# A change to a kernel

A Trainium2 kernel in raw Bass. Each change is traced through the code before it is run; then its result is given, and at the end why.

## The inputs

From the reference program:

~~~python
D_MODEL = 1024
BATCH = 1
SEQ = 256
DEPTH = 1
CHUNK = 64
ATT_HEADS = 8
HEAD_DIM = 64
ATT_WIDTH = ATT_HEADS * HEAD_DIM
LRU_WIDTH = D_MODEL - ATT_WIDTH
LRU_BLOCKS = 8
LRU_BLOCK_DIM = LRU_WIDTH // LRU_BLOCKS
CONV_WIDTH = 4
LRU_C = 8.0
Q_BLOCK = 128
N_GROUPS = 4
EXPERTS_PER_GROUP = 8
TOP_K_INNER = 2
D_EXPERT = 256
RMS_EPS = 1e-6
IN_SIZES = (ATT_WIDTH, ATT_WIDTH, ATT_WIDTH, ATT_HEADS, LRU_WIDTH, LRU_WIDTH)
IN_COLS = sum(IN_SIZES)
DEPTH_2 = 4
N_MIXERS = 3
D_FF = 2816
NORM_EPS = 1e-6
HALF_STEP = 0.5
ML_HEADS = 4
ML_DQK = D_MODEL // 8
ML_DV = D_MODEL // 4
ML_CHUNK = 64
ML_CONV = 4
ML_GATE_CAP = 15.0
ML_IN = 2 * ML_HEADS * ML_DQK + 2 * ML_HEADS * ML_DV + 2 * ML_HEADS
RW_HEAD = 64
RW_HEADS = D_MODEL // RW_HEAD
RW_LORA_W = 64
RW_LORA_A = 64
RW_LORA_G = 128
RW_LN_EPS = 64e-5
RT_HEADS = 4
RT_DK = D_MODEL // RT_HEADS
RT_DV = 2 * RT_DK
RT_CHUNK = 128
RT_ROPE_BASE = 10000.0
RT_IN = 2 * RT_HEADS * RT_DK + 2 * RT_HEADS * RT_DV
F32 = jnp.float32
def setup_inputs(seed=0):
    out = dict(first_inputs(seed))
    for name, value in second_inputs(seed + 1).items():
        if name != "x":
            out[name + "_2"] = value
    return out
def setup_inputs(seed=0):
    import zlib
    import numpy as np
    out = dict(_drawn_inputs(seed))
    spreads = {}
    factors = {'b_a': 8.0, 'b_x': 4.278, 'b_group': 2.821}
    for name, (base, spread) in spreads.items():
        noise = np.random.default_rng([zlib.crc32(name.encode()), seed]).standard_normal(out[name].shape)
        drawn = base * np.exp(spread * noise) if base else spread * noise
        out[name] = jnp.asarray(drawn.astype(out[name].dtype))
    for name, factor in factors.items():
        out[name] = (out[name] * factor).astype(out[name].dtype)
    return out
~~~

## The kernel

This version passes the check below. Parts that the changes do not touch are left out, as marked.

~~~python
from contextlib import ExitStack
import concourse.bass as bass
import numpy as np
from concourse import mybir
F32, F32R, I32 = mybir.dt.float32, mybir.dt.float32r, mybir.dt.int32
ACT, ALU = mybir.ActivationFunctionType, mybir.AluOpType
AX = mybir.AxisListType.X
P, T, D = 128, 256, 1024
KT, TT = D // P, T // P
RING, BANKS = 3, 4
PW = 256
EPS = 1e-6
# ... lines 13 to 16 left out
GROUPS, PER_GROUP = 4, 8
# ... lines 18 to 22 left out
RW_HEADS, RW_N, RW_CHUNK = 16, 64, 64
# ... lines 24 to 27 left out
                     ("w0", 8), ("a0", 8), ("k_k", 8), ("k_a", 8), ("r_k", 8), ("ln_g", 8), ("ln_b", 8), ("final", 8)):
    VEC[_name] = (_at, _rows)
    _at += _rows
VEC_ROWS = _at
VEC_TILES = -(-VEC_ROWS // P)
CON = {}
# ... lines 34 to 40 stand in the diff
CON_COLS = _at
def shape_constants():
    c = np.zeros((P, CON_COLS), np.float32)
    s, t = np.arange(P)[:, None], np.arange(P)[None, :]
    def put(name, value):
        c[:, CON[name][0]:CON[name][0] + CON[name][1]] = value
    s2, t2 = s % RW_CHUNK, t[:, 0:RW_CHUNK]
    put("ident", s == t)
    put("tri", s <= t)
    put("ones", 1.0)
    put("neg_qk", np.where(t <= s, 0.0, -1e30))
    put("neg_st", np.where(s <= t, 0.0, -1e30))
    put("strict", s2 < t2)
    put("incl", s2 <= t2)
    put("ident2", s2 == t2)
# ... lines 56 to 62 stand in the diff
    exponent = np.linspace(0.0, 1.0, RT_DK // 2, dtype=np.float32)
    put("freq", (np.float32(1.0) / (np.float32(10000.0) ** exponent))[:, None])
    put("rev4", (4.0 - np.arange(4))[None, :])
    put("rev8", (8.0 - np.arange(8))[None, :])
    put("quarter", np.pi / 2)
    put("slot", t + 1.0)
    return c
def decay_constants():
    log_gamma = np.log((1.0 - 2.0 ** (-5.0 - np.arange(RT_HEADS, dtype=np.float32))).astype(np.float32))
    diff = np.arange(T)[None, :] - np.arange(P)[:, None]
    d = [np.where(diff >= 0, np.exp(g * np.maximum(diff, 0)), 0.0) for g in log_gamma]
# ... lines 74 to 91 left out
        self.end = "load"
# ... lines 93 to 99 left out
        if self.end in ("plain", "norm"):
# ... lines 101 to 106 left out
        self.end = "ready"
# ... lines 108 to 112 left out
        self.end, self.times, self.late, self.home = kind, times, [self.p - 2, self.p - 1], home
# ... lines 114 to 121 left out
def block_kernel(nc, d, out, consts, decays):
    ctx = ExitStack()
    with ctx:
        def sem(name):
            return ctx.enter_context(nc.semaphore(name))
        base = nc.sbuf_base
# ... lines 128 to 133 left out
        X = sb("X", [P, TT, D])
# ... lines 135 to 179 left out
        bank = [ctx.enter_context(nc.psum_tensor(f"bank{i}", [P, 512], F32)) for i in range(BANKS)]
        acc = [ctx.enter_context(nc.psum_tensor(f"acc{i}", [P, 512], F32)) for i in range(BANKS)]
# ... lines 182 to 225 left out
        def C(name, rows=P):
            a, n = CON[name]
            return con[0:rows, a:a + n]
# ... lines 229 to 231 left out
        ident = C("ident")
# ... lines 233 to 241 left out
        def row_view(slot, rows=P, tiles=2):
            return raw[0:rows, slot, 0:tiles * D].rearrange("p (k c) -> p k c", c=D)
        def act_split(act, slot, loads, used, size=KT * PW, rows=P):
# ... lines 245 to 247 left out
            act.activation(w_hi[0:rows, slot, 0:size], raw[0:rows, slot, 0:size], ACT.Copy).then_inc(hi_made, 1)
# ... lines 249 to 266 left out
        def wait_evacuated(eng, n):
            eng.wait_ge(evacuated[n % BANKS], n // BANKS + 1)
# ... lines 269 to 281 left out
        def pe_wide(pe, b, slot, m):
            def product(k, low):
# ... lines 284 to 292 left out
        def pe_columns_tok(pe, b, slot, hi=act_hi, lo=act_lo):
            for t in range(TT):
                for k in range(KT):
                    w, tok = slice(k * PW, k * PW + PW), slice(t * P, t * P + P)
# ... lines 297 to 299 left out
        def pe_narrow_half(pe, n, t, a, cols, wait=None):
            for k in range(KT):
                if wait:
                    wait(k)
                tok = slice(t * P, t * P + P)
# ... lines 305 to 313 left out
        def pe_rows(pe, slot, k0, start, hi=mix_hi, lo=mix_lo):
            for k in range(2):
                for t in range(TT):
                    for half in range(2):
                        w, tok = slice(k * D + half * 512, k * D + half * 512 + 512), slice(t * P, t * P + P)
# ... lines 319 to 321 left out
        def pe_last_rows(pe, panels, ready, between=None):
            for t in range(TT):
                tok = slice(t * P, t * P + P)
# ... lines 325 to 345 left out
        def pe_project(pe, c, panels, columns, first=0, **more):
# ... lines 347 to 358 left out
        def act_high(act, c, t, scale, dst=act_hi):
# ... lines 360 to 369 left out
        def act_cross(act, c, g=None, dst=act_hi, low=True, late=True, between=None, home=None, deferred=False):
# ... lines 371 to 385 left out
            def spread(t):
                act.wait_ge(x_rstd, 2 * c.x_stats + t + 1)
                act.activation(diag[:, t, :], ident, ACT.Copy, scale=rstd[:, 2 + t:3 + t]).then_inc(diag_ready, 1)
# ... lines 389 to 397 left out
            if home is not None:
                q = c.late[0] + RING
                act.wait_ge(raw_loaded[q % RING], 16 * loads(q))
                act.activation(home_of(home)[0][:, :], raw[:, q % RING, :], ACT.Copy).then_inc(hi_made, 1)
# ... lines 402 to 447 left out
        def dve_lower(dve, c, t, scale):
            for j in range(KT // 2):
                dve.wait_ge(norm_hi, 8 * c.norms + 4 * t + j + 1)
                for m in range(2):
                    k, tok = 2 * j + m, slice(t * P, t * P + P)
# ... lines 453 to 575 left out
        def pe_turn(pe, c, t, low=True, quarter=None, n=None):
# ... lines 577 to 579 left out
            for k in range(KT):
                if quarter is not None and k in (0, 2):
                    pe.wait_ge(x_quarter, quarter + 2 * t + k // 2 + 1)
                if k in (4, 6):
                    if t == 0:
                        pe_result_free(pe, n + k // 2)
                    elif low:
                        pe.wait_ge(normed, 8 * (c.lows - (quarter is not None)) + k // 2 + 1)
# ... lines 588 to 601 left out
            def wait(k):
                if k % 2 == 0:
                    pe.wait_ge(normed, 8 * (c.lows - 1) + 4 * t + k // 2 + 1)
            return wait
        def pe_half(pe, b, weights, t, wait=None, between=None):
            for k in range(KT):
# ... lines 608 to 611 left out
                w, tok = slice(k * PW, k * PW + PW), slice(t * P, t * P + P)
# ... lines 613 to 615 left out
        def pe_half_part(pe, b, weights, t, low):
            for k in range(KT):
                dst, w, tok = bank[b][:, t * PW:t * PW + PW], slice(k * PW, k * PW + PW), slice(t * P, t * P + P)
# ... lines 619 to 627 left out
        def pe_cross_raw(pe, c, home):
            p, n = c.p, c.n
            first, second = (w_hi[:, p % RING, :], w_lo[:, p % RING, :]), home_of(home)
# ... lines 631 to 638 left out
            pe_half(pe, n % BANKS, first, 1, after_norm(pe, c, 1)).then_inc(tensor_done, 1)
            pe_half(pe, (n + 1) % BANKS, second, 1).then_inc(tensor_done, 1)
# ... lines 641 to 643 left out
        def pe_cross_halves(pe, c, home=None):
            p, n = c.p, c.n
            first, second = ((w_hi[:, q % RING, :], w_lo[:, q % RING, :]) for q in (p, p + 1))
            home = home if c.end == "norm" else None
            if home is not None:
                second = home_of(home)
# ... lines 650 to 670 left out
            pe_half(pe, n % BANKS, first, 1, after_norm(pe, c, 1)).then_inc(tensor_done, 1)
            pe_half(pe, (n + 1) % BANKS, second, 1).then_inc(tensor_done, 1)
# ... lines 673 to 675 left out
        def pool_load_gain(pool, c, src):
            if c.gain:
                pool.wait_ge(x_quarter, 4 * c.x)
            pool.dma_start(gain[:, :], src.partition_broadcast(P)).then_inc(gain_loaded, 16)
# ... lines 680 to 746 left out
        def act_units(act, c, units):
            p0, r0, e0 = c.p, c.n, c.e
            def cross(u, h, j, i):
                for m in range(2):
                    r = r0 + 2 + 4 * (u - 1) + 2 * j + m
                    act.wait_ge(tensor_done, 10 * i + (e0 + 2 + 5 * (u - 1) + 2 * j + m + 1))
                    act.activation(scratch[:, h, (2 * j + m) * T:(2 * j + m + 1) * T], bank[r % BANKS][:, T:2 * T],
                                   ACT.Copy).then_inc(cross_copied, 1)
# ... lines 755 to 757 left out
            def cast(u, h, i):
                act.wait_ge(product_made, 4 * i + (2 * c.silus + 2 * u))
                act.activation(mix_hi[:, 2 * h:2 * h + 2, :].rearrange("p a b -> p (a b)"), gated[:, h, :],
                               ACT.Copy).then_inc(hi_done, 1)
# ... lines 762 to 774 left out
            act.activation(tok_rows[:, :], acc[1][:, 0:T], ACT.Copy).then_inc(tok_copied, 1)
# ... lines 776 to 797 left out
        def dve_units(dve, c, units):
# ... lines 799 to 813 left out
            def product(un, h, i):
# ... lines 815 to 868 left out
        for name, (first, rows) in VEC.items():
            src = vec_src[name].rearrange("a (k p) -> (a k) p", p=P)
# ... lines 871 to 912 left out
        class Steps:
            def __init__(self, name, steps):
                self.sem, self.at, self.size, self.count = sem(name), {k: i for i, k in enumerate(steps)}, len(steps), 0
            def done(self, ins, key, rep=0):
                assert self.count == rep * self.size + self.at[key], (key, self.count)
                self.count += 1
                ins.then_inc(self.sem, 1)
            def wait(self, eng, key, rep=0):
                eng.wait_ge(self.sem, rep * self.size + self.at[key] + 1)
# ... lines 922 to 974 left out
        def pool_att(pool, c):
# ... lines 976 to 990 left out
            for m, w in ((a_bd, d["w_a"]), (x_bd, d["w_x"])):
                for h in range(2):
                    src = w[0].rearrange("(t h) i j -> h i t j", h=2)[h]
# ... lines 994 to 1013 left out
            def done(last):
                last.then_inc(tensor_done, 1)
# ... lines 1016 to 1100 left out
        def act_att(act, c):
# ... lines 1102 to 1108 left out
            def got(*key):
                act.wait_ge(tensor_done, E[key])
                return bank[N[key] % BANKS]
            def read(last, *key):
                last.then_inc(evacuated[N[key] % BANKS], 1)
# ... lines 1114 to 1220 left out
        def dve_att(dve, c):
# ... lines 1222 to 1230 left out
            def read(last, *key):
                last.then_inc(evacuated[N[key] % BANKS], 1)
# ... lines 1233 to 1409 left out
        def sp_moe(sp, c):
# ... lines 1411 to 1415 left out
            first = [sp.value_load(g_id[0:1, r:r + 1], min_val=0, max_val=GROUPS - 1) * PER_GROUP for r in range(GROUPS)]
            for (kind, u), p in MOE_PAN.items():
# ... lines 1418 to 1420 left out
                src = flat[kind][bass.ds(first[u // PER_GROUP] + u % PER_GROUP, 1)].rearrange("a p k c -> p (a k) c")
                dst = moe_slab(p).rearrange("p (k c) -> p k c", c=D if kind == "D" else PW)
                sp.dma_start(dst, src).then_inc(moe_loaded[at], 16)
        def pe_moe(pe, c):
# ... lines 1425 to 1467 left out
            for j in range(4):
                b = result("share", j)
                for h in range(2):
                    e = 2 * j + h
                    for t in range(TT):
                        last = pe.matmul(b[:, h * T + t * P:h * T + t * P + P], combine[:, t, e:e + 1].to_broadcast([P, P]),
                                         ident, start=True, stop=True)
# ... lines 1475 to 1563 left out
            def got(*key):
                act.wait_ge(tensor_done, E[key])
                return bank[N[key] % BANKS] if key in N else None
# ... lines 1567 to 1641 left out
        def dve_moe(dve, c):
# ... lines 1643 to 1657 left out
            def got(*key):
                dve.wait_ge(tensor_done, E[key])
                return bank[N[key] % BANKS] if key in N else None
            def read(last, *key):
                last.then_inc(evacuated[N[key] % BANKS], 1)
# ... lines 1663 to 1701 left out
            own(dve.scalar_tensor_tensor(g_key[:, :], b[:, 8:12], 4.0, C("rev4"), ALU.mult, ALU.add))
# ... lines 1703 to 1757 left out
            def product(u):
# ... lines 1759 to 1826 left out
        def pe_final(pe, c):
            p, n, quarter = c.p, c.n, c.quarter
            first, second = ((w_hi[:, q % RING, :], w_lo[:, q % RING, :]) for q in (p, p + 1))
# ... lines 1830 to 1877 left out
        def dve_final(dve, c):
# ... lines 1879 to 1886 left out
            def x_sum(first, t):
                dve.wait_ge(x_quarter, first + 2 * t + 2)
# ... lines 1889 to 1991 left out
        def pe_ml(pe, c, r):
# ... lines 1993 to 1997 left out
            def done(last):
                last.then_inc(tensor_done, 1)
# ... lines 2000 to 2050 left out
            one = C("ones")[:, 0:1]
# ... lines 2052 to 2077 left out
        def act_ml(act, c, r):
            act_cross(act, c, norm_col(3 * r, 2), home=ML_HOME)
            N, E = ml_places(c)
            def got(*key):
                act.wait_ge(tensor_done, E[key])
                return bank[N[key] % BANKS] if key in N else acc[key[1]]
            def read(last, *key):
                last.then_inc(evacuated[N[key] % BANKS], 1)
# ... lines 2086 to 2162 left out
        def dve_ml(dve, c, r):
# ... lines 2164 to 2168 left out
            def got(*key):
                dve.wait_ge(tensor_done, E[key])
                return bank[N[key] % BANKS] if key in N else acc[key[1]]
            def read(last, *key):
                last.then_inc(evacuated[N[key] % BANKS], 1)
# ... lines 2174 to 2176 left out
            def conv(j):
                wait_evacuated(dve, N["q", j])
                for tap in range(4):
                    for k in (2 * j, 2 * j + 1):
                        src, w = ml_in[:, k, tap:tap + T], V("ml_conv", (4 * r + tap) * 8 + k)
# ... lines 2182 to 2232 left out
            dve.nop().then_inc(evacuated[N["den",] % BANKS], 1)
# ... lines 2234 to 2239 left out
            def out(j):
# ... lines 2241 to 2247 left out
                dve.nop().then_inc(evacuated[N["turn", j] % BANKS], 1)
# ... lines 2249 to 2319 left out
        def pe_rt(pe, c):
# ... lines 2321 to 2325 left out
            def done(last):
                last.then_inc(tensor_done, 1)
# ... lines 2328 to 2341 left out
            def retained(h):
                v = slice(h * RT_DV, (h + 1) * RT_DV)
                if h < 2:
                    rt_dve.wait(pe, f"S{2 * h + 1}")
# ... lines 2346 to 2391 left out
        def act_rt(act, c):
# ... lines 2393 to 2416 left out
            def high(h):
                rt_dve.wait(act, f"mixed{h}")
                for i in range(2):
                    hi, lo, k = rt_out(4 * h + 2 * i)
                    act.activation(hi[:, k:k + 2, :], rt_g[:, 4 * h + 2 * i:4 * h + 2 * i + 2, :],
                                   ACT.Copy).then_inc(hi_done, 1)
# ... lines 2423 to 2453 left out
        def dve_rt(dve, c):
# ... lines 2455 to 2463 left out
                own(dve.tensor_scalar(rt_ang, rt_pos, C("freq"), None, ALU.mult))
# ... lines 2465 to 2496 left out
            def decayed(h):
                dve.wait_ge(tensor_done, E["S", h])
# ... lines 2499 to 2577 left out
        L, CHUNKS = RW_CHUNK, T // RW_CHUNK
        (rw_s0,) = layout("rw_low", ("s0", [P, 8, T]), at=scratch_at)
        (rw_g,) = layout("rw_gate", ("g", [P, 8, T]), at=scratch_at + 8192)
        rw_h, rw_xx, rw_r, rw_k, rw_v, rw_a, rw_w, rw_tmp, rw_end, rw_norm, rw_mean, rw_var, rw_ka = layout(
# ... lines 2582 to 2587 left out
        rw_bonus, rw_ak, rw_rb, rw_rk = layout("rwm", ("bonus", [P, 8, T]), ("ak", [P, CHUNKS, 512]),
                                               ("rb", [P, 8, T]), ("rk", [P, 8, T]), at=act_at)
        (rw_S,) = layout("rws", ("S", [P, 2, 512]), at=gain_at)
        chunked = lambda a: a[:, :, :].rearrange("p (c x) t -> p c (x t)", c=CHUNKS)
        rw_Z, rw_Y, rw_inv = chunked(rw_s0), chunked(rw_xx), chunked(rw_w)
        rw_rhs, rw_u = rw_tmp[:, 0, :], rw_tmp[:, 1, :]
# ... lines 2594 to 2596 left out
        RW_PAN = {"k": 0, "l1": 4, "l2": 5, "r": 6, "v": 10, "out": 14}
        rw_extra, rw_extra2 = sem("rw_extra_loaded"), sem("rw_extra2_loaded")
        rw_mixed, rw_mhi, rw_mlow = sem("rw_mixed"), sem("rw_mixed_high"), sem("rw_mixed_low")
        rw_lora_high, rw_lora_low = sem("rw_lora_high"), sem("rw_lora_low")
        rw_cleared = sem("rw_cleared")
# ... lines 2602 to 2622 stand in the diff
            RW_DVE += [("centre", ch - 1), ("var", ch - 1)] * (ch >= 1)
            RW_DVE += [("out", 1), ("low", 1), ("scale", 2)] if ch == 3 else [("S", ch, 0), ("S", ch, 1)]
            RW_DVE += [("scale", ch - 1)] * (1 <= ch < 3) + [("out", 0)] * (ch == 2)
# ... lines 2626 to 2636 stand in the diff
        def rw_moved(c):
            c.p += 14; c.n += len(RW_RES); c.e += len(RW_EV)
        def rw_set(x):
            return (mix_hi, mix_lo) if RW_MIXES.index(x) % 2 else (act_hi, act_lo)
        def rw_mix(x):
            return rw_a if x in "ka" else rw_s0
# ... lines 2643 to 2669 left out
        def pe_rw(pe, c):
            pe_cross(pe, c, low=False)
            N, E = rw_places(c)
            def B(*key):
                pe_result_free(pe, N[key])
                return bank[N[key] % BANKS]
            def done(last):
                last.then_inc(tensor_done, 1)
            def mix_ready(x):
                i = RW_MIXES.index(x)
                def wait(k):
                    if k % 2 == 0:
                        pe.wait_ge(rw_mlow, 4 * i + k // 2 + 1)
# ... lines 2683 to 2724 left out
            for j in range(4):
                b = B("norm", j)
                for m in range(2):
                    for t in range(TT):
                        k = 2 * j + m
                        for par in range(2):
                            last = pe.matmul(b[64 * par:64 * par + 64, m * T + t * P:m * T + t * P + P],
                                             rw_norm[:, t, 2 * k + par:2 * k + par + 1].to_broadcast([P, RW_N]), ident,
# ... lines 2733 to 2736 left out
            rw_dve.wait(pe, "prod")
            for j in range(4):
                b = B("bonus", j)
                done(pe.matmul(b[:, :], C("head_ones"), rw_s0[:, 2 * j:2 * j + 2, :].rearrange("p a t -> p (a t)"),
                               start=True, stop=True))
            def each(k0=0, k1=8):
                for k in range(k0, k1):
# ... lines 2744 to 2791 stand in the diff
                b = B("turn", *part)
                rw_dve.wait(pe, ("scale", *part))
                k0, k1 = rw_cols(part)
                for k, rows in each(k0, k1):
                    last = pe.matmul(b[rows, k * L:k * L + L], rw_Y[rows, part[0], k * L:k * L + L], ident[rows, rows],
# ... lines 2797 to 2837 stand in the diff
                rw_dve.wait(pe, ("low", 3, j // 2) if t else ("low", 1))
                for half in halves:
                    for k in range(2):
                        w = slice(k * D + half * 512, k * D + half * 512 + 512)
                        w_high, w_low = (w_hi[:, p % RING, w], w_lo[:, p % RING, w]) if j < 3 else (a[:, w] for a in home_of(RW_HOME))
                        last = split_product(pe, acc[2 * t + half][:, :], mix_hi[:, 2 * j + k, tok], mix_lo[:, 2 * j + k, tok],
# ... lines 2844 to 2847 left out
            rw_act.wait(pe, ("rhs", 3, 1))
# ... lines 2849 to 2864 left out
        def act_rw(act, c):
# ... lines 2866 to 2869 left out
            def got(*key):
                act.wait_ge(tensor_done, E[key])
                return bank[N[key] % BANKS]
            def read(last, *key):
                last.then_inc(evacuated[N[key] % BANKS], 1)
            def high(x, quarters=range(4)):
# ... lines 2876 to 2878 left out
                for q in quarters:
                    act.wait_ge(rw_mixed, 4 * i + q + 1)
                    act.activation(rw_set(x)[0][:, 2 * q:2 * q + 2, :], rw_mix(x)[:, 2 * q:2 * q + 2, :],
                                   ACT.Copy).then_inc(rw_mhi, 1)
# ... lines 2883 to 2889 left out
            def lora(i, x, rows, f):
# ... lines 2891 to 2894 left out
                act.activation(rw_lora_hi[:, i, :], rw_lora[:, i, :], ACT.Copy).then_inc(rw_lora_high, 1)
# ... lines 2896 to 2903 left out
            def second(x, dst, v):
# ... lines 2905 to 2910 left out
            def blend(j):
                if j >= 2:
                    rw_dve.wait(act, ("kprime", j - 2))
# ... lines 2914 to 2960 left out
            rw_dve.wait(act, "xx")
# ... lines 2962 to 2964 left out
            rw_act.done(act.activation(rw_end[:, :, :], rw_w[:, :, L - 1::L], ACT.Exp, scale=-KAPPA), "end")
            rw_act.wait(act, "end")
            rw_act.done(act.activation(rw_w[:, :, :], rw_w[:, :, :], ACT.Exp, scale=-KAPPA), "e-")
            r_copy(2)
            ahead(11, E["r", 2])
            r_copy(3)
            ahead(12, E["r", 3])
            rw_dve.wait(act, "kk")
            for j in range(4):
                b = got("v", j)
# ... lines 2975 to 2990 stand in the diff
                rw_dve.wait(act, ("centre", *part))
                rw_act.done(act.activation(rw_Z[:, part[0], cols], rw_Y[:, part[0], cols], ACT.Square), ("square", *part))
            def high_out(*part):
                k0, k1 = rw_cols(part)
                rw_dve.wait(act, ("out", *part))
                rw_act.done(act.activation(mix_hi[:, k0:k1, part[0] * L:part[0] * L + L],
                                           rw_Y[:, part[0], k0 * L:k1 * L].rearrange("p (k s) -> p k s", s=L), ACT.Copy),
                            ("high", *part))
            for ch in range(CHUNKS):
# ... lines 3000 to 3019 left out
            act.activation(home_of(RW_HOME)[0][:, :], raw[:, q % RING, :], ACT.Copy).then_inc(hi_made, 1)
# ... lines 3021 to 3027 left out
        def dve_rw(dve, c):
# ... lines 3029 to 3031 left out
            def got(*key):
                dve.wait_ge(tensor_done, E[key])
                return bank[N[key] % BANKS]
            def read(last, *key):
                last.then_inc(evacuated[N[key] % BANKS], 1)
# ... lines 3037 to 3095 left out
                    last = dve.tensor_tensor_scan(rw_w[:, k, :], C("restart"), rw_w[:, k, :], 0.0, ALU.mult, ALU.add)
# ... lines 3097 to 3101 left out
            for j in range(4):
                two = slice(2 * j, 2 * j + 2)
                rw_act.wait(dve, ("m", j))
# ... lines 3105 to 3115 left out
            rw_dve.done(dve.tensor_tensor(rw_a[:, :, :], rw_a[:, :, :], rw_h[:, :, :], ALU.mult), "kk")
            low("v")
            ahead(9)
            rw_act.wait(dve, "e+")
            rw_dve.wait(dve, "kk")
            rw_dve.done(dve.tensor_tensor(rw_a[:, :, :], rw_a[:, :, :], rw_xx[:, :, :], ALU.mult), "b+")
            ahead(10)
            rw_act.wait(dve, "e-")
            kk, e = (a[:, :, :].rearrange("p k (c s) -> p k c s", s=L) for a in (rw_h, rw_w))
# ... lines 3125 to 3139 left out
            rw_dve.wait(dve, "prod")
            dve.tensor_tensor(rw_k[:, :, :], rw_k[:, :, :], rw_xx[:, :, :], ALU.mult)
            rw_dve.done(dve.tensor_tensor(rw_r[:, :, :], rw_r[:, :, :], rw_w[:, :, :], ALU.mult), "tilde")
            ahead(14)
            ahead(15)
            for j in range(4):
# ... lines 3146 to 3148 left out
                if j == 3:
                    wait_evacuated(dve, N["bonus", 2])
                last = dve.tensor_tensor(rw_bonus[:, two, :], b[:, :].rearrange("p (m t) -> p m t", m=2), rw_v[:, two, :],
                                         ALU.mult)
                read(last, "bonus", j)
            wait_evacuated(dve, N["bonus", 3])
            rw_dve.done(dve.nop(), "bonus")
            rw_dve.wait(dve, "tilde")
            def mask(name):
# ... lines 3158 to 3196 stand in the diff
                k0, k1 = rw_cols(part)
                ch = part[0]
                y = eight(rw_Y[:, ch, k0 * L:k1 * L])
                for half in range(2):
                    if len(part) == 1 or half == part[1]:
# ... lines 3202 to 3204 left out
                rw_dve.done(dve.scalar_tensor_tensor(y, spread(mean, k1 - k0), -1.0 / RW_N, y, ALU.mult, ALU.add),
                            ("centre", *part))
            def var(*part):
                k0, k1 = rw_cols(part)
                rw_act.wait(dve, ("square", *part))
# ... lines 3210 to 3216 left out
            def out(*part):
                k0, k1 = rw_cols(part)
                ch = part[0]
                tok = slice(ch * L, ch * L + L)
                y = eight(rw_Y[:, ch, k0 * L:k1 * L])
                b = got("turn", *part)
                rw_pool.wait(dve, "bonus")
# ... lines 3224 to 3226 left out
            def low_out(*part):
                k0, k1 = rw_cols(part)
                rw_act.wait(dve, ("high", *part))
                rw_dve.done(dve.tensor_tensor(mix_lo[:, k0:k1, part[0] * L:part[0] * L + L], eight(rw_Y[:, part[0], k0 * L:k1 * L]),
                                              mix_hi[:, k0:k1, part[0] * L:part[0] * L + L].bitcast(F32), ALU.subtract), ("low", *part))
            def state(ch, half):
                cols = slice(256 * half, 256 * half + 256)
                new, old = rw_S[:, (ch + 1) % 2, cols], rw_S[:, ch % 2, cols]
                end = rw_end[:, 4 * half:4 * half + 4, ch:ch + 1].to_broadcast([P, 4, RW_N])
                dve.wait_ge(tensor_done, E["S", ch, half])
                if ch == 0:
                    last = dve.tensor_tensor(eight(new), eight(acc[2 + half][:, 0:256]), end, ALU.mult)
                else:
                    own(dve.tensor_tensor(new, old, acc[2 + half][:, 0:256], ALU.add))
                    last = dve.tensor_tensor(eight(new), eight(new), end, ALU.mult)
                rw_dve.done(last, ("S", ch, half))
# ... lines 3243 to 3277 left out
        def pool_rw(pool, c):
# ... lines 3279 to 3287 left out
            rw_dve.wait(pool, "bonus")
# ... lines 3289 to 3298 left out
            for ch in range(CHUNKS):
                for part in RW_PARTS[ch]:
                    k0, k1 = rw_cols(part)
                    v = rw_var[:, ch, k0:k1]
                    rw_dve.wait(pool, ("var", *part))
# ... lines 3304 to 3316 left out
        at = 0
# ... lines 3318 to 3324 left out
        def _(sp):
# ... lines 3326 to 3331 left out
            for t in range(TT):
                sp.wait_ge(x_quarter, 4 * (LAST_X - 1) + 2 * t + 2)
                sp.dma_start(out[0, t * P:t * P + P, :], X[:, t, :]).then_inc(out_stored, 16)
# ... lines 3335 to 3398 left out
~~~

## The check

Each version is built for the chip and then run in the instruction-level simulator with its race detector on. The run must end, and the outputs must be finite and agree with the reference within bounds. A version can fail by a data race, a semaphore race, a deadlock, NaN or inf, wrong values, a read of memory that it has not written, or a refusal by the build. The simulator fills memory that was never written with NaN and refuses most reads of bytes that still belong to an earlier tile. The race detector takes semaphore waits and drains, with what follows from them, as order. Queue order serves between TensorE's matmuls and transposes, except in the row-tile case below; on another engine it does not order a compute instruction's write after an earlier compute instruction's read, whatever the distance. It also counts as data races, when nothing orders them, two engines on one PSUM bank and 32-partition quadrant, reads included; two matmuls from different row tiles of one tiling mode into one bank and quadrant; and two Pool instructions in which different Q7 cores both read or both write the same 16 partitions, the cores being counted from each operand's start partition. A wait on an engine's compute instruction covers its earlier compute instructions. Most reads of SBUF or PSUM bytes last written under another tensor's name are refused, padding included.

## Change 1, to the kernel above

~~~diff
--- before.py
+++ after.py
@@ -34,7 +34,7 @@
 _at = 0
 for _name, _cols in (("ident", P), ("tri", P), ("ones", P), ("neg_qk", P), ("neg_st", P), ("strict", 64), ("incl", 64),
                      ("level0_ts", 64), ("level0", 64), ("level1", 64), ("level2", 64), ("level3", 64), ("level4", 64),
-                     ("level5", 64), ("ident2", 64), ("head_ones", P), ("head_sel", 2), ("restart", T), ("freq", 1), ("rev4", 4),
+                     ("level5", 64), ("level1_ts", 64), ("level2_ts", 64), ("level3_ts", 64), ("level4_ts", 64), ("ident2", 64), ("head_ones", P), ("head_sel", 2), ("restart", T), ("freq", 1), ("rev4", 4),
                      ("rev8", 8), ("quarter", 1), ("slot", P)):
     CON[_name] = (_at, _cols)
     _at += _cols
@@ -56,7 +56,8 @@
     for level in range(6):
         b = 2 ** level
         put(f"level{level}", (s2 // (2 * b) == t2 // (2 * b)) & (s2 // b % 2 == 0) & (t2 // b % 2 == 1))
-    put("level0_ts", (s2 // 2 == t2 // 2) & (s2 % 2 == 1) & (t2 % 2 == 0))
+        if level < 5:
+            put(f"level{level}_ts", (s2 // (2 * b) == t2 // (2 * b)) & (s2 // b % 2 == 1) & (t2 // b % 2 == 0))
     put("head_ones", s // RW_N == t // RW_N)
     put("head_sel", s // RW_N == np.arange(2)[None, :])
     put("restart", (np.arange(T) % RW_CHUNK != 0)[None, :])
@@ -2602,21 +2603,26 @@
         RW_EV = [("k", j) for j in range(4)] + [("l1", x) for x in "wag"] + [("sum",)]
         RW_EV += [("l2", x, j) for x in "wag" for j in range(4)] + [("r", 0)] + [("norm", j) for j in range(4)]
         RW_EV += [("r", j) for j in range(1, 4)] + [("v", j) for j in range(4)] + [("bonus", j) for j in range(4)]
-        RW_EV += [(x, c) for c in range(CHUNKS) for x in ("T", "BT", "ak", "rb", "rk", "V2", "K2", "B2")]
-        for l in range(1, 6):
-            RW_EV += [("Z", ch, l) for ch in range(CHUNKS)]
-            RW_EV += [(x, ch, l) for ch in range(CHUNKS) for x in "YX" if x == "Y" or l < 5]
+        RW_EV += [(x, 0) for x in ("T", "ak", "BT", "rk", "rb", "V2", "B2", "K2")]
+        RW_EV += [(x, c) for c in range(1, CHUNKS) for x in ("T", "Ti", "BT", "ak", "rb", "rk", "B2", "V2", "K2")]
+        for l in range(1, 5):
+            RW_EV += [("Z", 0, l), ("Z", 1, l)] + [("Y", 3, l - 1)] * (l > 1) + [("Z", 2, l), ("X", 0, l), ("Z", 3, l)]
+            RW_EV += [("Y", 0, l), ("X", 1, l), ("Y", 1, l), ("X", 2, l), ("Y", 2, l), ("X", 3, l)]
+        RW_EV += [("Z", 0, 5), ("Z", 1, 5), ("Y", 3, 4), ("Z", 2, 5), ("Y", 0, 5), ("Z", 3, 5)] + [("Y", ch, 5) for ch in (1, 2, 3)]
         for ch in range(CHUNKS):
             RW_EV += [("rhs", ch, 0), ("rhs", ch, 1)]
             RW_EV += [("u", ch, 0), ("u", ch, 1)] + [("turn", ch - 2)] * (ch >= 2)
             RW_EV += [("S", ch, 0), ("S", ch, 1)] * (ch < 3) + [("y", ch, 0), ("y", ch, 1)]
         RW_EV += [("turn", 2), ("turn", 3, 0), ("turn", 3, 1)]
         RW_DONE = {k: j + 1 for j, k in enumerate(RW_EV)}
-        RW_RES = {k: j for j, k in enumerate(k for k in RW_EV if k[0] not in ("T", "rhs", "S"))}
+        RW_RES = {k: j for j, k in enumerate(k for k in RW_EV if k[0] not in ("T", "rhs", "S", "Z") and k[0:2] != ("X", 3))}
+        Z_BANK = [0, 1, 2, 0]
+        RW_SWAP = [0, 1, 1, 1]
+        rw_L = [rw_tmp[:, 0, :], rw_tmp[:, 1, :], rw_S[:, 0, :], rw_S[:, 1, :]]
         RW_PARTS = {ch: [(ch,)] if ch < 3 else [(3, 0), (3, 1)] for ch in range(CHUNKS)}
-        RW_DVE = ["xx"] + [("kprime", j) for j in range(4)] + ["kk", "b+", "a-", "prod", "tilde", "bonus"] + [("link", ch, 1) for ch in range(CHUNKS)]
-        for l in range(2, 6):
-            RW_DVE += [("link", ch, l) for ch in range(CHUNKS)]
+        RW_DVE = ["xx"] + [("kprime", j) for j in range(4)] + ["kk", "b+", "a-", "prod", "tilde", "bonus"] + [("base", ch) for ch in range(CHUNKS)]
+        for l in range(1, 5):
+            RW_DVE += [("X", 0, l), ("Y", 0, l)] + [("X", ch, l) for ch in (1, 2, 3)] + [("Y", ch, l) for ch in (1, 2, 3)]
         RW_DVE += [("inv", ch) for ch in range(CHUNKS)]
         for ch in range(CHUNKS):
             RW_DVE += [("low", ch - 3)] * (ch >= 3)
@@ -2626,11 +2632,17 @@
         RW_DVE += [("centre", 3, 0), ("centre", 3, 1), ("var", 3, 0), ("var", 3, 1), ("out", 2)]
         RW_DVE += [("scale", 3, 0), ("scale", 3, 1), ("low", 2), ("out", 3, 0), ("low", 3, 0), ("out", 3, 1), ("low", 3, 1)]
         rw_dve = Steps("rw_dve", RW_DVE)
-        RW_ACT = [("m", j) for j in range(4)] + ["e+", "end", "e-"]
+        RW_ACT = [("m", j) for j in range(4)] + ["e+", "end", "e-", "fill"] + [("Z", ch, l) for l in range(1, 6) for ch in range(CHUNKS)]
         for ch in range(CHUNKS):
             RW_ACT += [("rhs", ch, 0), ("rhs", ch, 1)] + [("square", ch - 1)] * (ch >= 1) + [("high", ch - 2)] * (ch >= 2)
         RW_ACT += [("square", 3, 0), ("square", 3, 1), ("high", 2), ("high", 3, 0), ("high", 3, 1)]
         rw_act = Steps("rw_act", RW_ACT)
+        RW_PE = []
+        for ch in range(CHUNKS):
+            RW_PE += [("kv", ch, 0), ("kv", ch, 1)] * (ch < 3)
+            for half in range(2):
+                RW_PE += [("rkv", ch, half)] + [("akv", ch + 1, half)] * (ch < 3)
+        rw_pe = Steps("rw_pe", RW_PE)
         rw_pool = Steps("rw_pool", ["ka", "norm", "bonus"] + [("rstd", *p) for ch in range(CHUNKS) for p in RW_PARTS[ch]])
         def rw_places(c):
             return {k: c.n + j for k, j in RW_RES.items()}, {k: c.e + j for k, j in RW_DONE.items()}
@@ -2744,48 +2756,85 @@
                     for par in range(2):
                         yield k, slice(64 * par, 64 * par + 64)
             rw_dve.wait(pe, "tilde")
-            for ch in range(CHUNKS):
-                tok = slice(ch * L, ch * L + L)
-                for x, left, right in (("T", rw_a, rw_h), ("BT", rw_h, rw_a), ("ak", rw_k, rw_h), ("rb", rw_a, rw_r),
-                                       ("rk", rw_k, rw_r), ("V2", rw_v, None), ("K2", rw_k, None), ("B2", rw_a, None)):
-                    b = acc[ch] if x == "T" else B(x, ch)
-                    for k, rows in each():
-                        last = pe.matmul(b[rows, k * L:k * L + L], left[rows, k, tok],
-                                         right[rows, k, tok] if right is not None else ident[rows, rows],
-                                         start=True, stop=True)
-                    done(last)
-            for l in range(1, 6):
-                for ch in range(CHUNKS):
-                    b = B("Z", ch, l)
-                    rw_dve.wait(pe, ("link", ch, l))
-                    for k, rows in each():
-                        at = (rows, ch, slice(k * L, k * L + L))
-                        last = pe.matmul(b[rows, k * L:k * L + L], rw_Z[at], rw_Y[at], start=True, stop=True)
-                    done(last)
-                for ch in range(CHUNKS):
-                    for x in "YX":
-                        if x == "X" and l == 5:
-                            continue
-                        b = B(x, ch, l)
-                        if x == "Y":
-                            wait_evacuated(pe, N["Z", ch, l])
-                        for k, rows in each():
-                            at = (rows, ch, slice(k * L, k * L + L))
-                            left, right = (rw_Z[at], rw_inv[at]) if x == "Y" else (rw_inv[at], rw_Z[at])
-                            last = pe.matmul(b[rows, k * L:k * L + L], left, right, start=True, stop=True)
-                        done(last)
-            def parts(half, b, left, right, start, stop):
-                for k, rows in each(4 * half, 4 * half + 4):
-                    at = slice(k % 4 * L, k % 4 * L + L)
-                    last = pe.matmul(b[rows, at], left(rows, k), right(rows, k), start=start and k == 4 * half,
-                                     stop=stop and k == 4 * half + 3)
-                return last
+            rows_of = [slice(0, 64), slice(64, 128)]
             def local(a, ch):
                 return lambda rows, k: a[rows, ch, k * L:k * L + L]
             def chunk_of(a, ch):
                 return lambda rows, k: a[rows, k, ch * L:ch * L + L]
             def small(a):
                 return lambda rows, k: a[rows, k * L:k * L + L]
+            def square_ident(rows, k):
+                return ident[rows, rows]
+            def one(k, b, left, right, src, dst):
+                for par in range(2):
+                    rows = rows_of[par ^ src]
+                    last = pe.matmul(b[rows_of[par ^ dst], k * L:k * L + L], left(rows, k), right(rows, k), start=True, stop=True)
+                return last
+            def alone(first):
+                for k in range(8):
+                    last = one(k, *first)
+                done(last)
+            def beside(first, second):
+                for k in range(8):
+                    last, other = one(k, *first), one(k, *second)
+                done(last)
+                done(other)
+            def chunk_product(x, ch):
+                left, right = {"T": (rw_a, rw_h), "Ti": (rw_a, rw_h), "BT": (rw_h, rw_a), "ak": (rw_k, rw_h), "rb": (rw_a, rw_r),
+                               "rk": (rw_k, rw_r), "V2": (rw_v, None), "K2": (rw_k, None), "B2": (rw_a, None)}[x]
+                return (acc[ch] if x == "T" else B(x, ch), chunk_of(left, ch),
+                        square_ident if right is None else chunk_of(right, ch), 0, int(x in ("Ti", "ak", "rk", "V2", "K2")))
+            for first, second in (("T", "ak"), ("BT", "rk"), ("rb", "V2"), ("B2", "K2")):
+                beside(chunk_product(first, 0), chunk_product(second, 0))
+            for ch in range(1, CHUNKS):
+                for first, second in (("T", "Ti"), ("BT", "ak"), ("rb", "rk"), ("B2", "V2")):
+                    beside(chunk_product(first, ch), chunk_product(second, ch))
+                alone(chunk_product("K2", ch))
+            def z(ch, l):
+                if l == 1:
+                    rw_dve.wait(pe, ("base", ch))
+                else:
+                    rw_dve.wait(pe, ("X", ch, l - 1))
+                if ch == 3:
+                    rw_act.wait(pe, ("Z", 0, l))
+                return acc[Z_BANK[ch]], small(rw_L[ch]), local(rw_Y, ch), 0, RW_SWAP[ch]
+            def grown(x, ch, l):
+                rw_act.wait(pe, ("Z", ch, l))
+                if l > 1:
+                    rw_dve.wait(pe, ("Y", ch, l - 1))
+                if x == "Y":
+                    return B(x, ch, l), local(rw_Z, ch), local(rw_inv, ch), RW_SWAP[ch], RW_SWAP[ch]
+                return acc[3] if ch == 3 else B(x, ch, l), local(rw_inv, ch), local(rw_Z, ch), RW_SWAP[ch], 0
+            for l in range(1, 6):
+                beside(z(0, l), z(1, l))
+                if l == 1:
+                    alone(z(2, l))
+                else:
+                    beside(grown("Y", 3, l - 1), z(2, l))
+                if l == 5:
+                    beside(grown("Y", 0, l), z(3, l))
+                    for ch in range(1, CHUNKS):
+                        alone(grown("Y", ch, l))
+                else:
+                    beside(grown("X", 0, l), z(3, l))
+                    beside(grown("Y", 0, l), grown("X", 1, l))
+                    beside(grown("Y", 1, l), grown("X", 2, l))
+                    beside(grown("Y", 2, l), grown("X", 3, l))
+            def part(k, half, b, left, right, src, dst, start, stop):
+                at = slice(k * L, k * L + L)
+                for par in range(2):
+                    rows = rows_of[par ^ src]
+                    last = pe.matmul(b[rows_of[par ^ dst], at], left(rows, 4 * half + k), right(rows, 4 * half + k),
+                                     start=start and k == 0, stop=stop and k == 3)
+                return last
+            def parts(*product):
+                for k in range(4):
+                    last = part(k, *product)
+                return last
+            def both_parts(first, second):
+                for k in range(4):
+                    last, other = part(k, *first), part(k, *second)
+                return last, other
             def state(ch):
                 return lambda rows, k: rw_S[rows, ch % 2, k * L:k * L + L]
             def turn(*part):
@@ -2797,41 +2846,49 @@
                                      start=True, stop=True)
                 done(last)
             for ch in range(CHUNKS):
+                swap = RW_SWAP[ch]
                 for half in range(2):
                     if ch == 0:
-                        rw_dve.wait(pe, ("inv", 3))
-                        done(parts(half, acc[half], local(rw_ak, 0), chunk_of(rw_v, 0), True, True))
+                        wait_evacuated(pe, N["V2", 0])
+                        done(parts(half, acc[half], local(rw_ak, 0), chunk_of(rw_v, 0), 1, swap, True, True))
                     else:
                         rw_dve.wait(pe, ("S", ch - 1, half))
-                        done(parts(half, acc[half], chunk_of(rw_h, ch), state(ch), False, True))
+                        rw_pe.wait(pe, ("akv", ch, half))
+                        done(parts(half, acc[half], chunk_of(rw_h, ch), state(ch), 0, swap, False, True))
                 if ch < 3:
+                    wait_evacuated(pe, N["K2", ch])
                     for half in range(2):
-                        parts(half, acc[2 + half], chunk_of(rw_k, ch), chunk_of(rw_v, ch), True, False)
+                        rw_pe.done(parts(half, acc[2 + half], chunk_of(rw_k, ch), chunk_of(rw_v, ch), 1, 0, True, False),
+                                   ("kv", ch, half))
                 for half in range(2):
                     b = B("u", ch, half)
+                    rw_dve.wait(pe, ("inv", ch))
                     rw_act.wait(pe, ("rhs", ch, half))
-                    for k, rows in each(4 * half, 4 * half + 4):
-                        last = pe.matmul(b[rows, k % 4 * L:k % 4 * L + L], rw_inv[rows, ch, k * L:k * L + L],
-                                         rw_rhs[rows, k * L:k * L + L], start=True, stop=True)
-                    done(last)
+                    done(parts(half, b, local(rw_inv, ch), small(rw_rhs), swap, 0, True, True))
                 if ch >= 2:
                     turn(ch - 2)
                 y = [B("y", ch, half) for half in range(2)]
                 for half in range(2):
-                    parts(half, y[half], chunk_of(rw_rk, ch), chunk_of(rw_v, ch), True, False)
+                    y_product = half, y[half], chunk_of(rw_rk, ch), chunk_of(rw_v, ch), 1, 0, True, False
+                    if ch < 3:
+                        wait_evacuated(pe, N["V2", ch + 1])
+                        last, other = both_parts(y_product, (half, acc[half], local(rw_ak, ch + 1), chunk_of(rw_v, ch + 1),
+                                                             1, RW_SWAP[ch + 1], True, False))
+                        rw_pe.done(last, ("rkv", ch, half))
+                        rw_pe.done(other, ("akv", ch + 1, half))
+                    else:
+                        rw_pe.done(parts(*y_product), ("rkv", ch, half))
                 for half in range(2):
                     wait_evacuated(pe, N["u", ch, half])
                     if ch < 3:
-                        done(parts(half, acc[2 + half], chunk_of(rw_a, ch), small(rw_u), False, True))
+                        rw_pe.wait(pe, ("kv", ch, half))
+                        done(parts(half, acc[2 + half], chunk_of(rw_a, ch), small(rw_u), 0, 0, False, True))
                 for half in range(2):
-                    last = parts(half, y[half], chunk_of(rw_rb, ch), small(rw_u), False, ch == 0)
+                    rw_pe.wait(pe, ("rkv", ch, half))
+                    last = parts(half, y[half], chunk_of(rw_rb, ch), small(rw_u), 0, 0, False, ch == 0)
                     if ch:
-                        last = parts(half, y[half], chunk_of(rw_r, ch), state(ch), False, True)
+                        last = parts(half, y[half], chunk_of(rw_r, ch), state(ch), 0, 0, False, True)
                     done(last)
-                if ch < 3:
-                    for half in range(2):
-                        rw_act.wait(pe, ("rhs", ch, half))
-                        parts(half, acc[half], local(rw_ak, ch + 1), chunk_of(rw_v, ch + 1), True, False)
             def out_rows(j, t, halves=(0, 1)):
                 p, tok = c.p + RW_PAN["out"] + j, slice(t * P, t * P + P)
                 pe.wait_ge(lo_made, p + 1)
@@ -2975,16 +3032,20 @@
                 read(act.activation(rw_v[:, 2 * j:2 * j + 2, :], b[:, :].rearrange("p (m t) -> p m t", m=2), ACT.Copy),
                      "v", j)
                 ahead(13 + j, E["v", j])
+            rw_dve.wait(act, "tilde")
+            diagonal = C("ident2").unsqueeze(1).to_broadcast([P, 8 * CHUNKS, L])
+            act.activation(rw_inv[:, :, :].rearrange("p c (k s) -> p (c k) s", s=L), diagonal, ACT.Copy)
+            rw_act.done(act.activation(rw_Y[:, :, :].rearrange("p c (k s) -> p (c k) s", s=L), diagonal, ACT.Copy), "fill")
             rw_dve.wait(act, "bonus")
             for ch in range(CHUNKS):
-                for x, dst in (("V2", rw_v), ("K2", rw_k), ("B2", rw_a)):
+                for x, dst in (("V2", rw_v), ("B2", rw_a), ("K2", rw_k)) if ch == 0 else (("B2", rw_a), ("V2", rw_v), ("K2", rw_k)):
                     b = got(x, ch)
                     read(act.activation(dst[:, :, ch * L:ch * L + L], b[:, :].rearrange("p (k s) -> p k s", s=L), ACT.Copy),
                          x, ch)
             for l in range(1, 6):
                 for ch in range(CHUNKS):
-                    b = got("Z", ch, l)
-                    read(act.activation(rw_Z[:, ch, :], b[:, :], ACT.Copy), "Z", ch, l)
+                    act.wait_ge(tensor_done, E["Z", ch, l])
+                    rw_act.done(act.activation(rw_Z[:, ch, :], acc[Z_BANK[ch]][:, :], ACT.Copy), ("Z", ch, l))
             def square(*part):
                 k0, k1 = rw_cols(part)
                 cols = slice(k0 * L, k1 * L)
@@ -3158,39 +3219,44 @@
                 return C(name).unsqueeze(1).to_broadcast([P, 8, L])
             def eight(a):
                 return a.rearrange("p (k s) -> p k s", s=L)
+            def where(dst, name, b):
+                return dve.copy_predicated(eight(dst), mask(name).bitcast(I32), eight(b))
+            def placed(x, ch, l):
+                dst = (rw_inv if x == "Y" else rw_Y)[:, ch, :]
+                name = f"level{l}" if x == "Y" else f"level{l}_ts"
+                if (x, ch) == ("X", 3):
+                    dve.wait_ge(tensor_done, E[x, ch, l])
+                    rw_dve.done(where(dst, name, acc[3][:, :]), (x, ch, l))
+                    return
+                read(where(dst, name, got(x, ch, l)[:, :]), x, ch, l)
+                rw_dve.done(dve.nop(), (x, ch, l) if l < 5 else ("inv", ch))
+            rw_act.wait(dve, "fill")
             for ch in range(CHUNKS):
-                inv, yt, z = eight(rw_inv[:, ch, :]), eight(rw_Y[:, ch, :]), eight(rw_Z[:, ch, :])
-                dve.wait_ge(tensor_done, E["T", ch])
-                own(dve.tensor_tensor(inv, eight(acc[ch][:, :]), mask("level0"), ALU.mult))
-                dve.tensor_tensor(inv, inv, mask("ident2"), ALU.add)
-                b = got("BT", ch)
-                read(dve.tensor_tensor(yt, eight(b[:, :]), mask("level0_ts"), ALU.mult), "BT", ch)
-                wait_evacuated(dve, N["BT", ch])
-                dve.tensor_tensor(yt, yt, mask("ident2"), ALU.add)
-                rw_dve.done(dve.tensor_tensor(z, eight(acc[ch][:, :]), mask("level1"), ALU.mult), ("link", ch, 1))
                 tok = slice(ch * L, ch * L + L)
-                for x, dst, m in (("ak", eight(rw_ak[:, ch, :]), "strict"), ("rb", rw_rb[:, :, tok], "incl"),
-                                  ("rk", rw_rk[:, :, tok], "incl")):
-                    b = got(x, ch)
-                    read(dve.tensor_tensor(dst, eight(b[:, :]), mask(m), ALU.mult), x, ch)
+                for x in ("ak", "BT", "rk", "rb") if ch == 0 else ("Ti", "BT", "ak", "rb", "rk"):
+                    b = got(x, ch)[:, :]
+                    if x == "Ti":
+                        last = where(rw_inv[:, ch, :], "level0", b)
+                    elif x == "BT":
+                        last = where(rw_Y[:, ch, :], "level0_ts", b)
+                    elif x == "ak":
+                        last = dve.tensor_tensor(eight(rw_ak[:, ch, :]), eight(b), mask("strict"), ALU.mult)
+                    else:
+                        last = dve.tensor_tensor((rw_rb if x == "rb" else rw_rk)[:, :, tok], eight(b), mask("incl"), ALU.mult)
+                    read(last, x, ch)
+                if ch == 0:
+                    where(rw_inv[:, ch, :], "level0", acc[ch][:, :])
+                rw_dve.done(dve.tensor_tensor(eight(rw_L[ch]), eight(acc[ch][:, :]), mask("strict"), ALU.mult), ("base", ch))
                 if ch == 0:
                     ahead(16)
-            for l in range(1, 6):
-                for ch in range(CHUNKS):
-                    inv, yt, z = rw_inv[:, ch, :], rw_Y[:, ch, :], rw_Z[:, ch, :]
-                    if l == 5:
-                        b = got("Y", ch, l)
-                        last = dve.tensor_tensor(inv, inv, b[:, :], ALU.add)
-                        read(last, "Y", ch, l)
-                        wait_evacuated(dve, N["Y", ch, l])
-                        rw_dve.done(dve.nop(), ("inv", ch))
-                        continue
-                    x = got("X", ch, l)
-                    b = got("Y", ch, l)
-                    read(dve.tensor_tensor(inv, inv, b[:, :], ALU.add), "Y", ch, l)
-                    read(dve.tensor_tensor(yt, yt, x[:, :], ALU.add), "X", ch, l)
-                    rw_dve.done(dve.tensor_tensor(eight(z), eight(acc[ch][:, :]), mask(f"level{l + 1}"), ALU.mult),
-                                ("link", ch, l + 1))
+            for l in range(1, 5):
+                placed("X", 0, l)
+                placed("Y", 0, l)
+                for x in "XY":
+                    for ch in range(1, CHUNKS):
+                        placed(x, ch, l)
+            for ch in range(CHUNKS):
+                placed("Y", ch, 5)
             def spread(a, n):
                 return a.unsqueeze(2).to_broadcast([P, n, RW_N])
             def centre(*part):
~~~

### Trace

1. The diff, in order.
 - Constants: `level1_ts`..`level4_ts` are added to `con` (256 more fp32 columns, 1 KiB per partition).
 - `RW_EV`, `RW_RES`: new event order. Z and ("X", 3) leave the rotating banks, "Ti" enters, and `Z_BANK`, `RW_SWAP`, `rw_L` appear.
 - `RW_DVE`, `RW_ACT`, `RW_PE`: "base", X, Y, "fill", Z, kv, rkv and akv steps, plus one new semaphore, `rw_pe`.
 - `pe_rw`: `beside`, `alone`, `z`, `grown`, `part`, with swapped partition halves.
 - `act_rw`: fills `rw_inv` and `rw_Y`, and copies Z from `acc`.
 - `dve_rw`: `copy_predicated` through `where`, and `placed` with a `nop` carrying the step increment.

2. Does the event order equal the issue order? Chunk 0 gives T,ak,BT,rk,rb,V2,B2,K2. Later chunks give T,Ti,BT,ak,rb,rk,B2,V2,K2. Level 1 gives Z0,Z1,Z2,X0,Z3,Y0,X1,Y1,X2,Y2,X3. Level 2 puts Y3(1) before Z2. Level 5 gives Z0,Z1,Y3(4),Z2,Y0,Z3,Y1,Y2,Y3. All match `RW_EV`, and the B() calls follow `RW_RES`.

3. Do the swapped halves agree? `Ti`, `ak`, `rk`, `V2` and `K2` are stored swapped. `inv` is swapped in chunks 1 to 3, and `rw_Y` and `rw_L` never are. Z has src 0 and dst swap. Y takes Z and inv from swap to swap. X goes from swap to 0. rhs lands at swap, and u reads inv and rhs at swap and returns to 0. `rk`·`v` and `k`·`v` use src 1, dst 0. Every product pairs operands of the same head.

4. Is the arithmetic still the inverse? `rw_L` is now the whole strict part. With `inv` block diagonal of size b, the level block of inv·L·inv is exactly inv_i·L_ij·inv_j, and `where` keeps only that block. X gives its transpose under `level{l}_ts`. The identity comes from "fill". Values hold.

5. Do different row tiles meet in one bank and quadrant? Inside `one`, each output half is always fed by one row tile, and the `beside` partners use different banks. y receives src 1 and then src 0, with `rw_pe.wait(pe, ("rkv", ch, half))` between. acc[2+half] has the "kv" wait and acc[half] the "akv" wait. Z3 follows Z0 in acc[0] after `rw_act.wait(pe, ("Z", 0, l))`. Z0 of the next level follows `grown("X", 3, l)`, which waited for act's Z3. Closed.

6. Is `acc` free for each new user? `z(ch, 1)` waits base ch, so T has been read. X3 in acc[3] comes after base 3, and its next use comes after `z(3, l+1)` waited X3. rhs 0 in acc[0] and acc[1] follows the waits in `grown("Y", 3, 5)` and `grown("Y", 1, 5)`. kv 0 in acc[3] follows z(3,5)'s wait for X(3,4). Closed.

7. Can the banks deadlock? In level 1 the results are X0,Y0,X1,Y1,X2,Y2, then Y3. X2 needs X0 free and Y2 needs Y0. DVE serves X0,Y0,X1,X2,X3,Y1,Y2,Y3. X3 is issued beside Y2, which needs only Y0, so Y1 is not needed earlier. X0(2) needs Y1(1), which DVE reaches after X3. Y1(2) needs Y3(1), already issued. Level 5 needs only older ones. No cycle.

8. Overwrites. The fill waits for "tilde", whose instruction and predecessors are the last printed readers of `rw_w` and `rw_xx`. `rw_L` of chunks 2 and 3 lies in `rw_S`, and S(0) writes only after PE's S event. B2 overwrites `rw_a` after T, Ti, BT and rb; K2 overwrites `rw_k` after ak and rk. `rw_inv` is written on Y's event, which follows X of the same chunk. Closed.

9. Operands: `where` has an SBUF mask viewed as I32, one PSUM source and an SBUF destination. 1.0 is nonzero as bits. The one-PSUM-input rule is kept.

10. What does the step increment in `placed` signify? The lines are `read(where(dst, name, got(x, ch, l)[:, :]), x, ch, l)` and then `rw_dve.done(dve.nop(), (x, ch, l) if l < 5 else ("inv", ch))`. The copy increments `evacuated`, and the nop increments `rw_dve`. The removed code had `wait_evacuated(dve, N["Y", ch, l])` before such a nop, and "bonus" still has one. The Trainium skill's page on PSUM states that a nop is run by the sequencer, which waits only for dispatch of earlier work, so its increment can fire while the engine instruction is in flight.

11. Does another wait cover the copy? Take X(1,1), result index 2 in level 1. It writes `rw_Y[:, 1, :]`. `z(1, 2)` waits only `rw_dve.wait(pe, ("X", ch, l - 1))`, the nop's count, then reads `local(rw_Y, 1)`. The evacuation of index 2 is waited for by index 6, Y3(1), issued after z(1,2). Before that, PE waited only for evacuations of index 0 (for X2) and index 1 (for Y2). X(0,1) is therefore covered by X2's bank wait, but X(1,1) is not.

12. Could a later real DVE increment cover it? X3's step sits on its copy, but z(1,2) needs a lower count. z(2,2) waits the nop of X(2,1) and additionally the bank wait of Y3(1), index 2, which does not cover index 4. The same gap stands for `("inv", ch)`: u(0) waits inv 0, whose nop follows the Y(0,5) copy directly. It recurs at every level, whatever the timing of the banks.

13. Would the check's rule that a wait on an engine's instruction covers earlier ones rescue it? That would hold if the nop counted as engine work. The skill classes it as sequencer-only, and the printed passing code puts a completion wait before the "bonus" and "inv" nops. That favours treating the pair as unordered. The nops at `evacuated[N["den",] % BANKS]` and the "turn" line have their preceding lines left out, so they decide nothing.

14. Weighing. Order, halves, mathematics, banks and row tiles hold. The one fault found is the missing completion wait between `where` and the nop, first exposed without cover at `z(1, 2)` reading `rw_Y` chunk 1 against the DVE copy of X(1,1). Step counts passing early could also count as a semaphore race, but the unordered SBUF read is the nearer form. The forecast is a data race, with some doubt about how the nop is modelled.

Verdict before the run: it fails with a data race (chance of passing: 30 in 100).

### Result

The version failed with a data race.

~~~text
RaceCondition: Single-core race (core 0)
READ(rw_xx_156) without proper synchronization with prior op WRITE(rw_xx_156) which is DVE instruction #1119, but this READ is only synchronized with DVE instructions through #1118.
Prior Instruction I-7032 : DVE CopyPredicated wait:S[tensor_done]>=473 out=[dt.float32@rw_xx_156_set+512:[[2048, 128], [1, 512]]] in=[dt.int32@con_58_set+1216:[[2064, 128], [0, 8], [1, 64]], dt.float32@bank2_set:[[512, 128], [1, 512]]]  update:S[evacuated2]++1
Current Instruction I-17292 :  PE Matmult out=[dt.float32@acc1_set+32768:[[512, 64], [1, 64]]] in=[dt.float32@rw_xx_156_set+512:[[2048, 64], [1, 64]], dt.float32@rw_tmp_162_set+512:[[1024, 64], [1, 64]]] start_tensor_calc=True stop_tensor_calc=True tile_size=(64, 64) tile_position=(0, 64) 
  Fil
~~~

## Trying a fix

Steps 10 to 12 found this fault. DVE #1119 is the X(1,1) copy: mask offset 1216 is `level1_ts`, output offset 512 chunk 1 of `rw_Y`. The PE read is `z(1, 2)`, with `rw_L[1]` into acc1; its nop wait reaches only #1118. A completion wait is owed.

~~~diff
--- before.py
+++ after.py
@@ -3230,4 +3230,5 @@
                     return
                 read(where(dst, name, got(x, ch, l)[:, :]), x, ch, l)
+                wait_evacuated(dve, N[x, ch, l])
                 rw_dve.done(dve.nop(), (x, ch, l) if l < 5 else ("inv", ch))
             rw_act.wait(dve, "fill")
~~~

The nop now follows completion of its own copy for every banked X and Y, including the `inv` steps; X3 already signals on its copy. Each new wait names an increment issued just before it, so it adds no cycle, and the bank's next reader is ordered behind that evacuation. No step or bank count moves. What remains is a fault that the race hid, in later levels, the chunk recurrence or values; the recounted waits there hold. Chance of passing: 85 in 100.

The patched version passed the check.

The run confirms that a completion wait before the nop cures the race; the patched version was not run on a chip. The wait also stands where bank-reuse waits already covered the read, as for X(0,1). With it, DVE issues nothing after each banked copy until that copy completes. The one hunk was tested for all these steps together, so, apart from the X(1,1) step that the message names, no run shows which of them needed it. The try says that the nop wait reaches #1118; the message gives #1118 as the reach of all the order before the read, which includes the bank waits of step 11, and does not credit the nop with it.

## Why change 1 failed

The deciding rule is the Trainium skill's PSUM page: a nop is a sequencer instruction, and its increment can fire while engine work is in flight. Before the change, the "link" steps sat on `tensor_tensor` instructions that followed the `rw_inv` and `rw_Y` writes, and the "inv" nop stood behind `wait_evacuated`. A chip could therefore read stale `rw_Y` (not run).

The trace in hindsight. The forecast was right, by the real cause. Steps 10 and 11 decided it.

Step 12 is false in "The same gap stands for `("inv", ch)`". The results run Y(0,5), Y(1,5), Y(2,5), Y(3,5), then u(0,0). With four banks, `B("u", 0, 0)` waits for the evacuation of Y(0,5), `B("u", 0, 1)` for Y(1,5), and the two y(0) banks for Y(2,5) and Y(3,5), all before the matching `rw_inv` read. This takes `pe_result_free`, whose body is left out, as the wait for the bank's previous result. The patched version's wait is thus extra order at the "inv" steps. Step 12's "It recurs at every level" is too wide as well: the gap is open at levels 1 to 4, for the X copies of chunks 1 and 2, while level 5 has only the Y copies just named. The banked Y copies of levels 1 to 4 are also covered by bank waits before their readers, on the same reading of `pe_result_free`.

The message settles step 13's doubt: the nop does not cover the copy.

To carry over. When a change moves a cross-engine step onto a nop that follows an engine write, check that a completion wait or an explicit drain stands before the nop, or that the consumer also waits on an increment carried by the write itself or by a later engine instruction or drain of the same engine; bank-reuse waits may cover some consumers and not others.
